# A change to a kernel

A Trainium2 kernel in raw Bass. Each change is traced through the code before it is run; then its result is given, and at the end why.

## The inputs

From the reference program:

~~~python
D_MODEL = 1024
BATCH = 1
SEQ = 1024
DEPTH = 2
DEC_BATCH = 8
DEC_SEQ = 4
PAST_LEN = 1024
PAGE_SIZE = 128
N_MIXERS = 2
N_SWA_LAYERS = (DEPTH + 1) // 2
N_MLA_LAYERS = DEPTH // 2
SWA_HEADS = 16
SWA_KV_HEADS = 4
SWA_GROUP = SWA_HEADS // SWA_KV_HEADS
SWA_HEAD_DIM = 64
WINDOW = 128
SWA_BLOCK = WINDOW
MLA_HEADS = 16
MLA_Q_LORA = 384
MLA_KV_LORA = 256
MLA_NOPE = 64
MLA_ROPE = 32
MLA_V = 64
MLA_Q_BLOCK = 128
ROPE_THETA = 10000.0
N_GROUPS = 8
EXPERTS_PER_GROUP = 8
N_EXPERTS = N_GROUPS * EXPERTS_PER_GROUP
TOP_K = 2
D_EXPERT = 256
MOE_BLOCK = 128
RMS_EPS = 1e-6
NEG_INF = -1e30
kernel_name = 'hybrid_swa_mla_hmoe_step'
~~~

The reference program's inputs, by name, type and shape:

~~~text
x_prompt: float32 [1, 1024, 1024]
x_sample: float32 [8, 4, 1024]
cache_swa_k: float32 [1, 8, 128, 4, 64]
cache_swa_v: float32 [1, 8, 128, 4, 64]
cache_mla_latent: float32 [1, 80, 128, 256]
cache_mla_krope: float32 [1, 80, 128, 32]
page_table: int32 [8, 8]
norm_attn: float32 [2, 1024]
norm_ffn: float32 [2, 1024]
norm_final: float32 [1024]
swa_w_qkv: float32 [1, 1024, 1536]
swa_b_qkv: float32 [1, 1536]
swa_sinks: float32 [1, 16]
swa_w_o: float32 [1, 1024, 1024]
swa_b_o: float32 [1, 1024]
mla_w_dqkv: float32 [1, 1024, 672]
mla_norm_q: float32 [1, 384]
mla_norm_kv: float32 [1, 256]
mla_w_uq: float32 [1, 384, 1536]
mla_w_uk: float32 [1, 256, 16, 64]
mla_w_uv: float32 [1, 256, 16, 64]
mla_w_o: float32 [1, 1024, 1024]
moe_w_group: float32 [2, 1024, 8]
moe_b_group: float32 [2, 8]
moe_w_expert: float32 [2, 1024, 64]
moe_b_expert: float32 [2, 64]
moe_w_gate: float32 [2, 64, 1024, 256]
moe_w_up: float32 [2, 64, 1024, 256]
moe_w_down: float32 [2, 64, 256, 1024]
~~~

## The kernel

This version passes the check below. Parts that the changes do not touch are left out, as marked.

~~~python
from contextlib import ExitStack
import numpy as np
import concourse.bass as bass
from concourse import mybir
F32 = mybir.dt.float32
I32 = mybir.dt.int32
ACT = mybir.ActivationFunctionType
ALU = mybir.AluOpType
AX = mybir.AxisListType
P = 128
D = 1024
SEQ = 1024
NB = 8
NT = 4
NS = NB * NT
# ... lines 16 to 19 left out
HEADS = 16
KVH = 4
GRP = HEADS // KVH
HD = 64
WIN = 128
QKV = (HEADS + 2 * KVH) * HD
KVW = KVH * HD
# ... lines 27 to 33 left out
PAGES = 8
# ... lines 35 to 37 left out
DE = 256
# ... lines 39 to 45 left out
NEG = -1e30
SLOPES = [2.0 ** (-8.0 * h / HEADS) for h in range(1, HEADS + 1)]
PAD_ROW = 4096
def shape_constants():
# ... lines 50 to 55 left out
    first = np.where(ok & (k >= WIN), -dist, NEG)
# ... lines 57 to 110 left out
    def __init__(self, eng, sem, per_tile=0):
        self.eng, self.sem, self.per_tile, self.base, self.n = eng, sem, per_tile, 0, 0
    def tile(self, t):
        self.base, self.n = t * self.per_tile, 0
    def link(self, ins):
        self.n += 1
        ins.then_inc(self.sem, 1)
        self.eng.wait_ge(self.sem, self.base + self.n)
# ... lines 119 to 122 left out
class Phase:
# ... lines 124 to 130 left out
    def sb(self, name, shape, dt=F32):
        return self.stack.enter_context(self.nc.sbuf_tensor(self.tag + name, shape, dt))
    def ps(self, name, shape, dt=F32):
        return self.stack.enter_context(self.nc.psum_tensor(self.tag + name, shape, dt))
# ... lines 135 to 139 left out
def swa_attention_phase(nc, io, dram, cst, space, outer):
    ident = cst["ident"]
    oT_all = space["oT"]
    PAIRS = HEADS // 2
    NU = PAIRS * PT
    with ExitStack() as stack:
# ... lines 146 to 154 left out
        vc = c.sb("vc", [P, NB, KVW])
# ... lines 156 to 158 left out
        ps_t = c.ps("ps_t", [P, 512])
        ps_q = c.ps("ps_q", [P, 512])
        ps_s = c.ps("ps_s", [P, 2, 2, 512])
        ps_p = c.ps("ps_p", [P, 4, P])
        ps_o = c.ps("ps_o", [P, 4, P])
        with ExitStack() as inner:
# ... lines 165 to 178 left out
            pT = c.sb("pT", [P, 2, 2, 2, 2, P])
            nm, den, tmp, esink = (c.sb(n, [P, HEADS]) for n in ("nm", "den", "tmp", "esink"))
# ... lines 181 to 192 left out
            pT_made, pT_done, o_made, o_done = (c.sem(n) for n in ("pT_made", "pT_done", "o_made", "o_done"))
            es_in, es_done, rden_done = c.sem("es_in"), c.sem("es_done"), c.sem("rden_done")
            chain, kv_out = c.sem("chain"), c.sem("kv_out")
            block = inner.enter_context(nc.Block(no_gpsimd_drain=True))
# ... lines 197 to 206 left out
            def _(eng):
# ... lines 208 to 243 left out
            def _(eng):
# ... lines 245 to 270 left out
            def _(eng):
# ... lines 272 to 287 left out
                def turned(key, t):
                    eng.wait_ge(t_made, rounds[key, t] + 1)
                    src = ps_t[:].rearrange("p (c j) -> p c j", c=4)
                    if key[0] == "r":
                        if t or key == "r1":
                            wait_if(eng, o_done, 2 * t + int(key[1]) - 1)
                        dst = rdB[:, int(key[1])]
                    elif key[0] == "k":
                        dst = kT[:, t % 3]
                    else:
                        a = 4 * int(key[1])
                        dst = hT[:, t % 2, a:a + 4] if key[0] == "h" else qT[:, t % 2, a:a + 4]
# ... lines 300 to 356 left out
            def _(eng):
# ... lines 358 to 377 left out
                def kv_parts(t):
# ... lines 379 to 384 left out
                    if t == PT - 1:
                        eng.tensor_tensor(klast[:, 0, :], ps_q[:, 0:KVW], bias[:, D:D + KVW], ALU.add).then_inc(klast_done, 1)
                    eng.tensor_tensor(v[:, t % 3, :], ps_q[:, KVW:], bias[:, D + KVW:], ALU.add).then_inc(kv_done, 1)
                    eng.tensor_tensor(kdup[:], k4(ps_q[:, 0:KVW]), k4(bias[:, D:D + KVW]), ALU.add).then_inc(kv_done, 1)
                def sample_out():
# ... lines 390 to 394 left out
                    eng.tensor_tensor(klast[0:NS, 1, :], ps_q[2 * NS:3 * NS, 0:KVW], bias[0:NS, D:D + KVW], ALU.add).then_inc(klast_done, 1)
                    eng.wait_ge(o_made, 4 * (PT - 2))
                    eng.tensor_tensor(v[0:NS, PT % 3, :], ps_q[2 * NS:3 * NS, KVW:], bias[0:NS, D + KVW:], ALU.add).then_inc(kv_done, 1)
                def recips(t, half):
# ... lines 399 to 405 left out
                    eng.tensor_copy(rdw[:, half], tmp[:, a:a + 8].unsqueeze(2).to_broadcast([P, 8, HD])).then_inc(rden_done, 1)
                def rows_out(t, half):
                    eng.wait_ge(t_done, rounds[f"r{half}", t] + 1)
                    eng.wait_ge(o_made, 4 * t + 2 * half + 2)
                    eng.tensor_tensor(oT_all[:, 4 * half:4 * half + 4, P * t:P * t + P], ps_o[:], rdB[:, half], ALU.mult).then_inc(o_done, 1)
# ... lines 411 to 419 left out
                for m in range(NU):
# ... lines 421 to 425 left out
                    for j in range(2):
                        eng.scalar_tensor_tensor(out=s[:, u, j, :], in0=dist[:, kind, :], scalar=SLOPES[2 * i + j],
                                                 in1=ps_s[:, u, j, 0:2 * WIN], op0=ALU.mult, op1=ALU.add).then_inc(chain, 1)
# ... lines 429 to 433 left out
                    eng.sem_inc(s_done, 1)
                    if i % 4 == 3:
                        a = 2 * i - 6
                        ch.link(eng.tensor_tensor(tmp[:, a:a + 8], nm[:, a:a + 8], sink[:, a:a + 8], ALU.add))
                        eng.sem_inc(es_in, 1)
# ... lines 439 to 459 left out
            def _(eng):
# ... lines 461 to 533 left out
                def values(n):
                    t, g = n // KVH, n % KVH
                    eng.wait_ge(pT_done, 2 * n + 2)
                    wait_if(eng, o_done, n // 2)
# ... lines 538 to 544 left out
                    ins.then_inc(o_made, 1)
# ... lines 546 to 562 left out
                for t in range(PT):
                    step = 0
                    for i in range(PAIRS):
# ... lines 566 to 573 left out
                        for _ in range(SHARE[i]):
# ... lines 575 to 592 left out
        swa_sample_attention(nc, io, dram, cst, oT_all, space["w_o"], stack, q, klast, v, sink, (kc, vc, sbias, owner, cache_in), ps_t, ps_q, ps_s, ps_p, ps_o)
def swa_sample_attention(nc, io, dram, cst, oT_all, w_o, stack, q, klast, v, sink, cached, ps_t, ps_q, ps_s, ps_p, ps_o):
    ident = cst["ident"]
    NK = WIN + NT
    kc, vc, bias, owner, cache_in = cached
    with ExitStack() as inner:
        c = Phase(nc, inner, "b_")
        vn = c.sb("vn", [NT, NB, KVW])
        sinkr = c.sb("sinkr", [P, 1])
        picked = c.sb("picked", [P, HEADS])
        qs = c.sb("qs", [P, NB, 2, 32])
        kT = c.sb("kT", [P, NB, 2, NK])
        s = c.sb("s", [P, NB, NK])
        nm, den, es, rden = (c.sb(n, [P, NB]) for n in ("nm", "den", "es", "rden"))
        pT = c.sb("pT", [P, NB, P])
        pnT = c.sb("pnT", [NT, NB, P])
        o = c.sb("o", [P, NB, HD])
        vn_in, outs, wo_in = c.sem("vn_in"), c.sem("outs"), c.sem("wo_in")
        (q_made, q_done, kn_done, kT_made, kT_done, s_made, nm_done, es_done, p_done, pT_made, pT_done, o_made, o_done, oT_made, copied,
         chain) = (c.sem(n) for n in ("q_made", "q_done", "kn_done", "kT_made", "kT_done", "s_made", "nm_done", "es_done", "p_done",
# ... lines 613 to 619 stand in the diff
                eng.dma_start(vn[:, b, :], v[NT * b:NT * b + NT, PT % 3, :]).then_inc(vn_in, 16)
            for n in range(2):
                for k in range(0, KC, 2):
                    cols = slice(512 * n, 512 * n + 512)
                    eng.dma_start(w_o[:, k:k + 2, cols], io["swa_w_o"][0].rearrange("(c p) n -> p c n", p=P)[:, k:k + 2, cols]).then_inc(wo_in, 16)
            for name, src, new in (("k", "cache_swa_k", klast[:, 1, :]), ("v", "cache_swa_v", v[:, PT % 3, :])):
                dst = io[f"o_swa_{name}_sample"][0].rearrange("b w g d -> b w (g d)")
                eng.dma_start(dst[:, 0:WIN - NT, :], io[src][0].rearrange("b w g d -> b w (g d)")[:, NT:, :]).then_inc(outs, 16)
                for b in range(NB):
                    eng.dma_start(dst[b, WIN - NT:, :], new[NT * b:NT * b + NT, :]).then_inc(outs, 16)
            eng.wait_ge(outs, 16 * 2 * (1 + NB))
            eng.wait_ge(wo_in, 16 * KC)
        @block.scalar
        def _(eng):
# ... lines 634 to 643 stand in the diff
            ch.link(eng.memset(qs[:], 0.0))
            eng.wait_ge(q_made, 1)
            for g in range(KVH):
                r = slice(HD * (g % 2), HD * (g % 2) + HD)
                src = flat[0:HD, NS * GRP * g:NS * GRP * (g + 1)].rearrange("p (j b t) -> p b j t", j=GRP, b=NB)
                eng.tensor_copy(qs[r, :, g // 2, 0:GRP * NT].rearrange("p b (j t) -> p b j t", j=GRP), src).then_inc(q_done, 1)
            eng.wait_ge(q_made, 2)
            for g in range(KVH):
                r = slice(HD * (g % 2), HD * (g % 2) + HD)
                src = ps_p[0:HD, 0, NS * g:NS * g + NS].rearrange("p (b t) -> p b t", b=NB)
# ... lines 654 to 660 stand in the diff
                eng.wait_ge(s_made, n + 1)
# ... lines 662 to 670 stand in the diff
                                (ps_t[:] if half else ps_p[:].rearrange("p a j -> p (a j)"))).then_inc(pT_done, 1)
                eng.tensor_copy(pnT[:, 4 * half:4 * half + 4].rearrange("p b r -> p (b r)"), (flat if half else ps_q[:])[0:NT]).then_inc(pT_done, 1)
# ... lines 673 to 692 stand in the diff
            for g in range(KVH):
                ins = eng.transpose(ps_p[0:HD, 0, NS * g:NS * g + NS], klast[0:NS, 1, HD * g:HD * g + HD], ident[0:NS, 0:NS])
            ins.then_inc(q_made, 1)
            eng.wait_ge(cache_in, 64)
            for n in range(4):
                for i in range(4):
                    ins = eng.transpose(banks[n][:, P * i:P * i + P], kc[:, 2 * n + i // 2, P * (i % 2):P * (i % 2) + P], ident[:])
                ins.then_inc(kT_made, 1)
            eng.wait_ge(q_done, KVH)
            eng.wait_ge(kn_done, KVH)
            for b in range(NB):
                if b % 3 == 0:
                    eng.wait_ge(kT_done, min(4, b // 2 + 2))
                a = (b % 3) * NK
                for g in range(KVH):
                    r = slice(HD * (g % 2), HD * (g % 2) + HD)
# ... lines 709 to 714 stand in the diff
                    eng.wait_ge(p_done, b + 1)
                    eng.transpose((ps_t[:] if half else ps_p[:].rearrange("p a j -> p (a j)"))[:, P * i:P * i + P], s[:, b, 0:WIN], ident[:])
                    ins = eng.transpose((flat if half else ps_q[:])[0:NT, P * i:P * i + P], s[:, b, WIN:], ident[:])
                ins.then_inc(pT_made, 1)
            eng.wait_ge(vn_in, 16 * NB)
# ... lines 720 to 733 stand in the diff
    ORDER = [0, PT] + list(range(1, PT))
    oT_all, xr, w_o, misc = space["oT"], space["xr"], space["w_o"], space["misc"]
    x = xr[:, 0:2 * D].rearrange("p (s d) -> p s d", s=2)
    gain = xr[:, 2 * D:3 * D]
    x1 = misc[:, 0:2 * D].rearrange("p (s d) -> p s d", s=2)
    b_out, junk = misc[:, 2 * D:3 * D], misc[:, 3 * D:4 * D]
    b_o = io["swa_b_o"]
    with ExitStack() as stack:
        c = Phase(nc, stack, f"m{layer}_")
        w = space["ring"]
        wr = c.sb("wr", [P, KC, NG + NE])
        b_r = c.sb("b_r", [P, NG + NE])
# ... lines 746 to 813 left out
        rows = lambda name: dram[name].rearrange("(t p) d -> t p d", p=P)
        prompt = io["x_prompt"][0].rearrange("(t p) d -> t p d", p=P)
        block = stack.enter_context(nc.Block(no_gpsimd_drain=True))
# ... lines 817 to 826 left out
        def _(eng):
            def load_gate_up(k):
                for s in range(2):
                    for n, src in enumerate((wg, wu)):
                        eng.dma_start(w[:, k % RING, s, n, :], src[2 * k + s]).then_inc(gu_in[k % RING], 16)
# ... lines 832 to 837 left out
            def load_x(i):
                t = ORDER[i]
                if layer:
                    src = rows("x_attn")[t]
                else:
                    src = dram["x0"] if t == PT else prompt[t]
                eng.dma_start(x[:, i % 2, :], src).then_inc(x_in[i % 2], 16)
            def overflow(j):
                for s in range(2):
                    e = eng.value_load(over_i[0:1, bass.ds(j + s * OVPAIRS, 1)], min_val=0, max_val=NE - 1)
                    for n, src in enumerate((wg, wu, wd)):
                        eng.dma_start(w[:, EPAIRS % RING, s, n, :], src[e]).then_inc(v_w_in, 16)
# ... lines 850 to 874 left out
        def _(eng):
            def gather(k):
                if k >= 3:
                    eng.wait_ge(xT_made, k - 2)
                eng.indirect_dma_start(out=xg[:, k % 3, :], out_offset=None, in_=dram["normed"],
                                       in_offset=bass.IndirectOffsetOnAxis(ap=toks_i[:, k:k + 1], axis=0),
                                       bounds_check=SEQ + NS - 1, oob_is_err=False).then_inc(xg_in[k % 3], 16)
            def gather_over(tok):
                eng.indirect_dma_start(out=xo[:], out_offset=None, in_=dram["normed"],
                                       in_offset=bass.IndirectOffsetOnAxis(ap=tok, axis=0),
                                       bounds_check=SEQ + NS - 1, oob_is_err=False).then_inc(v_x_in, 16)
            def overflow(j):
# ... lines 887 to 891 left out
                eng.indirect_dma_start(out=dram["expert_rows"], out_offset=bass.IndirectOffsetOnAxis(ap=row, axis=0),
                                       in_=y[:, 0, :], in_offset=None,
                                       bounds_check=2 * (SEQ + NS) - 1, oob_is_err=False).then_inc(v_y_out, 16)
# ... lines 895 to 906 left out
            for k in range(EPAIRS):
# ... lines 908 to 914 left out
                eng.indirect_dma_start(out=dram["expert_rows"], out_offset=bass.IndirectOffsetOnAxis(ap=rows_i[:, k:k + 1], axis=0),
                                       in_=y[:, k % 2, :], in_offset=None,
                                       bounds_check=2 * (SEQ + NS) - 1, oob_is_err=False).then_inc(y_out[k % 2], 16)
# ... lines 918 to 922 left out
        def _(eng):
# ... lines 924 to 931 left out
            def hoT_out(i):
                eng.wait_ge(hoT_made, i + 1)
                eng.copy(xT[:, 0], ps_x[:].rearrange("p (c j) -> p c j", c=KC)).then_inc(hoT_done, 1)
            for i, t in enumerate(ORDER):
# ... lines 936 to 944 left out
                eng.dma_start(rows("x_ffn")[t], x1[:, sl, :]).then_inc(x1_out[sl], 16)
# ... lines 946 to 948 left out
                eng.dma_start(rows("normed")[t], y[:, sl, :]).then_inc(h_out[sl], 16)
# ... lines 950 to 953 left out
            def xT_out(k):
# ... lines 955 to 957 left out
                eng.copy(xT[:, k % 2], ps_x[:].rearrange("p (c j) -> p c j", c=KC)).then_inc(xT_done, 1)
# ... lines 959 to 1000 left out
        def _(eng):
# ... lines 1002 to 1249 left out
        def _(eng):
# ... lines 1251 to 1314 left out
            def keep_busy(n):
                for _ in range(n):
                    eng.transpose(ps_v[:, 0:P], ident[:], ident[:])
# ... lines 1318 to 1404 left out
def mla_projection_phase(nc, io, dram, cst, gates, cT, krT, c_sample, w_uv, first, first_at, qT_out):
    ident = cst["ident"]
# ... lines 1407 to 1410 left out
    with ExitStack() as stack:
# ... lines 1412 to 1414 left out
        c.sb("first", [P, FIRST])
# ... lines 1416 to 1431 left out
        ps_t = c.ps("ps_t", [P, D])
        ps_a = c.ps("ps_a", [P, 2, 512])
# ... lines 1434 to 1443 left out
        rows = lambda name: dram[name].rearrange("(t p) d -> t p d", p=P)
# ... lines 1445 to 1450 left out
        block = stack.enter_context(nc.Block(no_gpsimd_drain=True))
        @block.sync
        def _(eng):
# ... lines 1454 to 1473 left out
        def _(eng):
# ... lines 1475 to 1488 left out
        def _(eng):
            eng.activation(table_row[:], cst["ones"][:, 0:1], ACT.Sqrt)
            qh = dram["q_heads"].rearrange("h d (t p) -> t d h p", p=P)
            def norm(i):
                sl = i % 2
                eng.wait_ge(x2_done, i + 1)
                eng.dma_start(rows("x_attn")[ORDER[i]], x[:, sl, :]).then_inc(x2_out[sl], 16)
# ... lines 1496 to 1499 left out
            def hT_out(i):
                eng.wait_ge(hT_made, i + 1)
                wait_if(eng, a_made, i)
                eng.copy(hT[:], ps_t[:].rearrange("p (c j) -> p c j", c=KC)).then_inc(hT_done, 1)
            def latents_in(i):
                eng.wait_ge(a_made, i + 1)
                wait_if(eng, c_done, i)
                if ORDER[i] == PT:
                    for j in range(4):
                        eng.copy(a[0:NS, CA * j:CA * j + CA], ps_a[NS * j:NS * j + NS, 0, 0:CA]).then_inc(a_done, 1)
                else:
                    eng.copy(a[:, 0:512], ps_a[:, 0, :]).then_inc(a_done, 1)
                    eng.copy(a[:, 512:DQ], ps_a[:, 1, 0:KB]).then_inc(a_done, 1)
# ... lines 1513 to 1521 left out
            def latents_out(i):
# ... lines 1523 to 1525 left out
                eng.copy(cqT[:, :, 0:r], ps_c[:, 0:QL].rearrange("p (c j) -> p c j", c=3)[:, :, 0:r]).then_inc(cT_done, 1)
                eng.copy(krT[NOPE:QD, place(i)], ps_c[0:ROPE, QL:QL + r]).then_inc(cT_done, 1)
                for k in range(2):
                    eng.copy(cT[:, k, place(i)], ps_a[:, 1, KB + P * k:KB + P * k + r]).then_inc(cT_done, 1)
# ... lines 1530 to 1538 left out
            def qT_copy(i, half):
# ... lines 1540 to 1543 left out
                eng.copy(qT[:, 8 * half:8 * half + 8, 0:r], ps_t[0:QD, :].rearrange("p (h j) -> p h j", h=8)[:, :, 0:r]).then_inc(qT_done, 1)
# ... lines 1545 to 1574 left out
        def _(eng):
# ... lines 1576 to 1590 left out
            def rotate(i, src, dst, heads, out_sem):
# ... lines 1592 to 1600 left out
                eng.sem_inc(out_sem, 1)
# ... lines 1602 to 1632 left out
        @block.tensor
        def _(eng):
            def h_turn(i):
                eng.wait_ge(h_done, i + 1)
                wait_if(eng, qT_done, 2 * i - 4)
                for k in range(KC):
                    ins = eng.transpose(ps_t[:, P * k:P * k + P], h[:, k::KC], ident[:])
                ins.then_inc(hT_made, 1)
            def latents(i, n):
# ... lines 1642 to 1646 left out
                for k in range(KC):
                    ins = eng.matmul(ps_a[:, n, 0:width], hT[:, k, :], w[:, k, 512 * n:512 * n + width], start=k == 0, stop=k == KC - 1)
                if n:
                    ins.then_inc(a_made, 1)
            def latents_sample(i):
                eng.wait_ge(hT_done, i + 1)
                eng.wait_ge(w_in, 32)
                for k in range(KC):
                    for j in range(4):
                        ins = eng.matmul(ps_a[NS * j:NS * j + NS, 0, 0:CA], hT[:, k, 0:NS], w[:, k, CA * j:CA * j + CA],
# ... lines 1657 to 1674 left out
            def c_turn(i):
                r, sl = count(i), i % 2
                eng.wait_ge(c_done, i + 1)
                eng.wait_ge(a_done, a_total(i))
                wait_if(eng, cT_done, 4 * i)
                for k in range(3):
                    eng.transpose(ps_c[:, P * k:P * k + r], cq[0:r, P * k:P * k + P], ident[0:r, 0:r])
                eng.transpose(ps_c[0:ROPE, QL:QL + r], kr[0:r, sl, :], ident[0:r, 0:r])
                for k in range(2):
                    ins = eng.transpose(ps_a[:, 1, KB + P * k:KB + P * k + r], ckv[0:r, sl, P * k:P * k + P], ident[0:r, 0:r])
                ins.then_inc(cT_made, 1)
            def q_turn(i, half):
                r = count(i)
                eng.wait_ge(qr_done, i + 1)
                eng.wait_ge(hT_done, min(i + 3, T))
                wait_if(eng, qT_done, 2 * i + half)
# ... lines 1691 to 1696 stand in the diff
                    latents_sample(i)
                else:
                    latents(i, 0)
                    if i >= 2:
                        q_turn(i - 2, 0)
                    latents(i, 1)
                if i >= 2:
                    q_turn(i - 2, 1)
                if i == 1:
                    eng.wait_ge(wq_in, 16 * 3)
                    queries_sample(0)
                elif i:
                    queries(i - 1, (0,))
                if i + 1 < T:
                    h_turn(i + 1)
                if i >= 2:
                    queries(i - 1, (1, 2))
                c_turn(i)
            queries(T - 1, (0,))
            q_turn(T - 2, 0)
# ... lines 1717 to 1724 stand in the diff
    UNITS = [(g, n, s) for g in range(2) for n in GROUPS[g] for s in range(2)]
# ... lines 1726 to 1732 stand in the diff
        return len([b for b in BIG if b < m])
    def blocks(n, a, b):
        if n >= 6:
            return slice(n - 6 + 2 * a, n - 6 + 2 * b - 1, 2)
        if n <= 1:
            return slice(16 + n + 2 * a, 16 + n + 2 * b - 1, 2)
        return slice(n - 2 + 4 * a, n - 2 + 4 * b - 3, 4)
    def bank(n, s):
        return 512 if n < 4 and s else 0
    def products(g):
        if g:
            return [[(4 * t + max(0, t - 2), 4 * t + 4, max(0, t - 2), t == 0, t == PT - 3)] for t in range(6)]
# ... lines 1745 to 1749 left out
    with ExitStack() as stack:
        c = Phase(nc, stack, "h_")
        v = c.sb("v", [P, PT, HEADS * HD])
        qT = c.sb("qT", [QD, 2, 2, SEQ])
        kT = c.sb("kT", [QD, 2, 2, SEQ])
        p = c.sb("p", [P, 2, SEQ])
        pT = [c.sb("pT0", [P, 2, 20, P]), c.sb("pT1", [P, 2, 24, P])]
        nm = c.sb("nm", [P, NU])
        den = c.sb("den", [P, 2, 4, 2])
        rden = c.sb("rden", [P, 2, 4, 2])
        rdw = c.sb("rdw", [P, 2, 4, 2, HD])
        rdB = c.sb("rdB", [P, 2, 512])
        ps_s = c.ps("ps_s", [P, 2, SEQ])
        ps_p = c.ps("ps_p", [P, SEQ])
# ... lines 1764 to 1766 left out
        (v_made, v_done, kn_made, kn_done, s_made, nm_done, p_done, pT_half, pT_made, pT_done, pT2_done, rden_done, rd_made, rd_done,
         chain) = (
            c.sem(n) for n in ("v_made", "v_done", "kn_made", "kn_done", "s_made", "nm_done", "p_done", "pT_half",
                               "pT_made", "pT_done", "pT2_done", "rden_done", "rd_made", "rd_done", "chain"))
        o_made, o_done = c.sems("o_made", 2), c.sems("o_done", 2)
        block = stack.enter_context(nc.Block())
        @block.sync
        def _(eng):
            eng.dma_start(wk[:], io["mla_w_uk"][0].rearrange("(c p) h d -> p c (h d)", p=P)).then_inc(wk_in, 16)
            for b in range(2):
                for s in range(2):
                    eng.dma_start(kT[NOPE:QD, b, s, :], krT[NOPE:QD, 0:SEQ]).then_inc(rot_in, 16)
            eng.wait_ge(qT_out, 16 * TILES)
            for cc in range(PAIRS):
                if cc >= 2:
                    eng.wait_ge(s_made, NU * (cc - 1))
                eng.dma_start(qT[:, cc % 2], dram["q_heads"][2 * cc:2 * cc + 2, :, 0:SEQ].rearrange("h d s -> d h s")).then_inc(q_in[cc % 2], 16)
                if cc == 1:
                    qh = dram["q_heads"]
                    for s in range(2):
                        eng.dma_start(ahead["qn"][NOPE * s:NOPE * s + NOPE], qh[s::2, 0:NOPE, SEQ:SEQ + NS].rearrange("h d r -> d h r")).then_inc(ahead_in, 16)
                        eng.dma_start(ahead["qr"][NOPE * s:NOPE * s + ROPE], qh[:, NOPE:QD, SEQ:SEQ + NS].rearrange("h d r -> d h r")).then_inc(ahead_in, 16)
# ... lines 1789 to 1791 left out
        @block.scalar
        def _(eng):
            for t in range(PT):
                eng.wait_ge(v_made, t + 1)
                eng.copy(v[:, t, :], ps_s[:, t % 2, :]).then_inc(v_done, 1)
            def keys_out(cc, half):
                cols = slice(512 * half, 512 * half + 512)
                eng.wait_ge(kn_made, 2 * cc + half + 1)
                eng.copy(kT[0:NOPE, cc % 2, 0, cols], ps_s[0:NOPE, half, 512:]).then_inc(kn_done, 1)
            def exps(m):
                g, n, s = UNITS[m % NU]
                width = P * (n + 1)
                eng.wait_ge(nm_done, m + 1)
# ... lines 1805 to 1810 left out
            def probs_out(m):
# ... lines 1812 to 1816 left out
                wait_if(eng, o_made[g], m // NU)
                b = min(n + 1, 4)
                at = bank(n, s)
                eng.copy(pT[g][:, s, blocks(n, 0, b), :], ps_p[:, at:at + P * b].rearrange("p (t j) -> p t j", j=P)).then_inc(pT_done, 1)
            def recips_out(r):
                eng.wait_ge(rd_made, r + 1)
                if r >= 2:
                    eng.wait_ge(o_done[r % 2], r // 2)
                eng.copy(rdB[:, r % 2, :], ps_s[:, 0, 512:]).then_inc(rd_done, 1)
# ... lines 1826 to 1840 left out
        @block.vector
        def _(eng):
            ch = Chain(eng, chain)
            def keys_out(cc, half):
                cols = slice(512 * half, 512 * half + 512)
                eng.wait_ge(kn_made, 2 * cc + half + 1)
                eng.tensor_copy(kT[0:NOPE, cc % 2, 1, cols], ps_s[NOPE:P, half, 512:]).then_inc(kn_done, 1)
            def probs_out(m):
# ... lines 1849 to 1852 left out
                wait_if(eng, o_made[g], m // NU)
                eng.tensor_copy(pT[g][:, s, blocks(n, 4, n + 1), :],
                                ps_p[:, 512:P * n + P].rearrange("p (t j) -> p t j", j=P)).then_inc(pT2_done, 1)
            def recips(r):
                eng.wait_ge(p_done, 8 * r + 8)
                wait_if(eng, rd_made, r - 1)
                ch.link(eng.reciprocal(rden[:, r % 2], den[:, r % 2]))
                eng.tensor_copy(rdw[:, r % 2], rden[:, r % 2].unsqueeze(3).to_broadcast([P, 4, 2, HD])).then_inc(rden_done, 1)
            def rows_out(r):
                cc, g = r // 2, r % 2
                eng.wait_ge(rd_done, r + 1)
                eng.wait_ge(o_made[g], cc + 1)
                if g:
                    eng.tensor_tensor(oT_all[:, cc, 2 * P:6 * P], ps_o[:, 1, :], rdB[:, 1, :], ALU.mult).then_inc(o_done[1], 1)
                else:
                    ch.link(eng.tensor_tensor(oT_all[:, cc, 6 * P:SEQ], ps_o[:, 0, 0:2 * P], rdB[:, 0, 0:2 * P], ALU.mult))
                    eng.tensor_tensor(oT_all[:, cc, 0:2 * P], ps_o[:, 0, 2 * P:], rdB[:, 0, 2 * P:], ALU.mult).then_inc(o_done[0], 1)
            keys_out(0, 0)
            keys_out(0, 1)
            for m in range(NU * PAIRS):
                cc, u = m // NU, m % NU
                g, n, s = UNITS[u]
                width = P * (n + 1)
                eng.wait_ge(s_made, m + 1)
                ch.link(eng.tensor_tensor(ps_s[:, m % 2, P * n:width], ps_s[:, m % 2, P * n:width], cst["causal"][:], ALU.add))
                eng.tensor_reduce(nm[:, u:u + 1], ps_s[:, m % 2, 0:width], AX.X, ALU.max, negate=True).then_inc(nm_done, 1)
                if m:
# ... lines 1880 to 1886 stand in the diff
                if u == 8 and cc:
                    rows_out(2 * cc - 1)
            probs_out(NU * PAIRS - 1)
            rows_out(2 * PAIRS - 2)
            recips(2 * PAIRS - 1)
            rows_out(2 * PAIRS - 1)
        @block.tensor
        def _(eng):
            for t in range(PT):
                if t >= 2:
                    eng.wait_ge(v_done, t - 1)
                for n in range(2):
                    for k in range(2):
                        ins = eng.matmul(ps_s[:, t % 2, 512 * n:512 * n + 512], cT[:, k, P * t:P * t + P], w_uv[:, k, 512 * n:512 * n + 512],
                                         start=k == 0, stop=k == 1)
                ins.then_inc(v_made, 1)
            def keys(cc, half):
                for k in range(2):
                    ins = eng.matmul(ps_s[:, half, 512:], wk[:, k, P * cc:P * cc + P], cT[:, k, 512 * half:512 * half + 512],
                                     start=k == 0, stop=k == 1)
                ins.then_inc(kn_made, 1)
            def scores(m):
# ... lines 1909 to 1921 left out
                for a in range(0, P * (n + 1), 512):
                    b = min(a + 512, P * (n + 1))
                    ins = eng.matmul(ps_s[:, m % 2, a:b], qT[:, cc % 2, s, P * n:P * n + P], kT[:, cc % 2, s, a:b], start=True, stop=True)
                ins.then_inc(s_made, 1)
            def turn(m):
                g, n, s = UNITS[m % NU]
                at = bank(n, s)
                after_small = m > 0 and UNITS[(m - 1) % NU][1] < 4
                eng.wait_ge(p_done, m + 1)
                if at:
# ... lines 1932 to 1936 left out
                for t in range(n + 1):
# ... lines 1938 to 1942 left out
                    ins = eng.transpose(ps_p[:, at + P * t:at + P * t + P], p[:, m % 2, P * t:P * t + P], ident[:])
                ins.then_inc(pT_made, 1)
            def recips_turn(r):
                eng.wait_ge(rden_done, r + 1)
                for i in range(4):
                    ins = eng.transpose(ps_s[:, 0, 512 + P * i:512 + P * i + P], rdw[:, r % 2, i].rearrange("p s d -> p (s d)"), ident[:])
                ins.then_inc(rd_made, 1)
            def values(r, i):
                cc, g = r // 2, r % 2
                if i == 0:
                    eng.wait_ge(pT_done, 8 * r + 8)
                    eng.wait_ge(pT2_done, bigs(8 * r + 8))
                    wait_if(eng, o_done[g], cc)
# ... lines 1956 to 1965 left out
                if i == 5:
                    ins.then_inc(o_made[g], 1)
# ... lines 1968 to 1992 left out
def mla_sample_phase(nc, io, dram, cst, cT, krT, c_sample, oT_all, w_uv, w_uk, ahead, w_o):
# ... lines 1994 to 1996 left out
    ident = cst["ident"]
# ... lines 1998 to 2002 left out
    with ExitStack() as stack:
# ... lines 2004 to 2017 left out
        nm, den, rden = (c.sb(n, [P, 3]) for n in ("nm", "den", "rden"))
        pT = c.sb("pT", [P, PAGES, P])
        pnT = c.sb("pnT", [NS, P])
        ol = c.sb("ol", [P, KVL])
        olT = c.sb("olT", [P, 2, HEADS, NB, NT])
        ps_a = c.ps("ps_a", [P, 2, 512])
        ps_s = c.ps("ps_s", [P, SEQ])
        ps_p = c.ps("ps_p", [P, SEQ])
# ... lines 2026 to 2029 left out
        (wT_made, wT0_done, wT1_done, ql_made, ql_done, t_made, tA_done, tD_done, s_made, sn_done, p_done, pT_made, pA_done, pD_done,
         o_made, o_done, oT_made, oT_done, y_made, y_done, chain, den_done) = (c.sem(n) for n in (
             "wT_made", "wT0_done", "wT1_done", "ql_made", "ql_done", "t_made", "tA_done", "tD_done", "s_made", "sn_done", "p_done",
             "pT_made", "pA_done", "pD_done", "o_made", "o_done", "oT_made", "oT_done", "y_made", "y_done", "chain", "den_done"))
        block = stack.enter_context(nc.Block(no_gpsimd_drain=True))
# ... lines 2035 to 2039 left out
        def load_pages(eng, odd, page_in):
            for b in range(NB):
# ... lines 2042 to 2045 left out
                if b >= 6:
                    eng.wait_ge(o_made, (b - 6) // 2 + 1)
# ... lines 2048 to 2051 left out
        def _(eng):
            load_pages(eng, 0, even_in)
        @block.gpsimd
        def _(eng):
            load_pages(eng, 1, odd_in)
        @block.scalar
        def _(eng):
# ... lines 2059 to 2061 left out
            def latents_out(i, groups):
                for g in groups:
                    j, k = g // 6, (g - 6 if g >= 6 else g)
                    eng.wait_ge(t_made, TURNED * i + g + 1)
                    eng.copy(cpT[:, j, :, 256 * k:256 * k + 256], ps_a[:, g % 2, :].rearrange("p (c j) -> p c j", c=2)).then_inc(tA_done, 1)
            eng.wait_ge(wT_made, 2)
            eng.copy(w_ukT[:, 4:8].rearrange("p h c j -> p (h c j)"), ps_p[:]).then_inc(wT1_done, 1)
            latents_out(0, (0, 1, 2, 3, 6, 7, 8, 9))
            for i in range(BP):
# ... lines 2071 to 2079 left out
                eng.activation(p[:, 0:SEQ], ps_s[:], ACT.Exp, bias=nm[:, 2:3], accum_out=den[:, 0:1]).then_inc(p_done, 1)
                eng.activation(p[:, SEQ:], sn[:], ACT.Exp, bias=nm[:, 2:3], accum_out=den[:, 1:2]).then_inc(p_done, 1)
                eng.wait_ge(pT_made, 2 * i + 1)
                wait_if(eng, o_made, i)
                eng.copy(pT[:, 0:4, :].rearrange("p a r -> p (a r)"), ps_p[:, 0:512]).then_inc(pA_done, 1)
# ... lines 2085 to 2088 left out
        def _(eng):
# ... lines 2090 to 2093 left out
            eng.tensor_copy(w_ukT[:, 0:4].rearrange("p h c j -> p (h c j)"), ps_a[:].rearrange("p a b -> p (a b)")).then_inc(wT0_done, 1)
# ... lines 2095 to 2098 left out
            for k in range(2):
                for s in range(2):
                    src = ps_s[:, 512 * s + 256 * k:512 * s + 256 * k + 256].rearrange("p (c b t) -> p c b t", c=HEADS // 2, b=NB)
                    ch.link(eng.tensor_copy(qlat[:, k].rearrange("p b (c s) t -> p s c b t", s=2)[:, s], src))
            eng.sem_inc(ql_done, 1)
            def rope_out(i):
                for half in range(2):
                    eng.wait_ge(t_made, TURNED * i + 5 + half)
                    eng.tensor_copy(rpT[:, 512 * half:512 * half + 512], ps_a[0:QD, half, :]).then_inc(tD_done, 1)
            rope_out(0)
            for i in range(BP):
# ... lines 2110 to 2114 left out
                eng.sem_inc(sn_done, 1)
# ... lines 2116 to 2133 left out
        def _(eng):
# ... lines 2135 to 2141 left out
            for cc in range(HEADS // 2):
                if cc == 4:
                    eng.wait_ge(wT1_done, 1)
                for k in range(2):
                    for s in range(2):
                        r = slice(NOPE * s, NOPE * s + NOPE)
                        at = 512 * s + 256 * k + NS * cc
# ... lines 2149 to 2233 left out
def final_phase(nc, io, dram, cst, gates, space):
    ident = cst["ident"]
    T = TILES
    count = lambda t: NS if t == PT else P
    with ExitStack() as stack:
# ... lines 2239 to 2248 left out
        block = stack.enter_context(nc.Block())
# ... lines 2250 to 2252 left out
        def _(eng):
# ... lines 2254 to 2256 left out
            for t in range(T):
                r = count(t)
                eng.wait_ge(y_done, t + 1)
                dst = io["o_y_sample"].rearrange("b t d -> (b t) d") if t == PT else prompt[t]
# ... lines 2261 to 2263 left out
        def _(eng):
# ... lines 2265 to 2272 left out
        def _(eng):
# ... lines 2274 to 2293 left out
        def _(eng):
# ... lines 2295 to 2311 left out
def reserve_rows(nc, outer, layer):
    right = lambda n, sh: outer.enter_context(nc.sbuf_tensor(n, sh, F32, side="right"))
    return {"oT": right(f"oT_all{layer}", [P, KC, ROWS])}
def reserve_projection(nc, outer, space, layer):
    space["w_o"] = outer.enter_context(nc.sbuf_tensor(f"w_o{layer}", [P, KC, D], F32, side="right"))
def reserve_norms(nc, outer, space, layer):
    right = lambda n, sh: outer.enter_context(nc.sbuf_tensor(n, sh, F32, side="right"))
# ... lines 2319 to 2327 left out
def reserve_ring(nc, outer, space, layer):
    outer.enter_context(nc.sbuf_tensor(f"first{layer}", [P, 2 * 3 * KC * DE], F32, side="right"))
# ... lines 2330 to 2336 left out
def build(nc, io):
    dram = {
        "x0": nc.dram_tensor("x0", (P, D), F32).ap(),
        "x_attn": nc.dram_tensor("x_attn", (ROWS, D), F32).ap(),
# ... lines 2341 to 2346 left out
    with ExitStack() as stack:
        c = Phase(nc, stack, "")
        cst = {
            "ident": c.sb("ident", [P, P]), "before": c.sb("before", [P, P]), "iota": c.sb("iota", [P, P]),
# ... lines 2351 to 2356 left out
        for layer in range(2):
            with ExitStack() as outer:
# ... lines 2359 to 2374 left out
                first, first_at = reserve_ring(nc, outer, space, layer)
# ... lines 2376 to 2398 left out
~~~

## The check

Each version is built for the chip and then run in the instruction-level simulator with its race detector on. The run must end, and the outputs must be finite and agree with the reference within bounds. A version can fail by a data race, a semaphore race, a deadlock, NaN or inf, wrong values, a read of memory that it has not written, or a refusal by the build. The simulator fills memory that was never written with NaN and refuses most reads of bytes that still belong to an earlier tile. The race detector takes semaphore waits and drains, with what follows from them, as order. Queue order serves between TensorE's matmuls and transposes, except in the row-tile case below; on another engine it does not order a compute instruction's write after an earlier compute instruction's read, whatever the distance. It also counts as data races, when nothing orders them, two engines on one PSUM bank and 32-partition quadrant, reads included; two matmuls from different row tiles of one tiling mode into one bank and quadrant; and two Pool instructions in which different Q7 cores both read or both write the same 16 partitions, the cores being counted from each operand's start partition. A wait on an engine's compute instruction covers its earlier compute instructions. Most reads of SBUF or PSUM bytes last written under another tensor's name are refused, padding included.

## Change 1, to the kernel above

~~~diff
--- before.py
+++ after.py
@@ -613,7 +613,14 @@
                                       "pT_made", "pT_done", "o_made", "o_done", "oT_made", "copied", "chain"))
         flat = ps_o[:].rearrange("p a j -> p (a j)")
         banks = [ps_s[:, n // 2, n % 2, :] for n in range(4)]
-        block = inner.enter_context(nc.Block())
+        rows = [banks[3 - half][:, 0:KVW].rearrange("p (b w) -> p b w", b=4) for half in range(2)]
+        def rows_out(copy, odd):
+            for j in range(2):
+                for cc in range(2):
+                    src = ps_p[HD * odd:HD * odd + HD].rearrange("p b (g r) -> p g b r", g=KVH)[:, :, :, 2 * NT * cc + NT * j:2 * NT * cc + NT * j + NT]
+                    dst = oT_all[HD * j:HD * j + HD, cc::2, SEQ:SEQ + NS].rearrange("p g (b o t) -> p o g b t", o=2, t=NT)[:, odd]
+                    copy(dst, src).then_inc(copied, 1)
+        block = inner.enter_context(nc.Block(no_gpsimd_drain=True))
         @block.sync
         def _(eng):
             for b in range(NB):
@@ -634,10 +641,12 @@
             for n in range(4):
                 eng.wait_ge(kT_made, n + 1)
                 eng.copy(kT[:, 2 * n:2 * n + 2, :, 0:WIN], banks[n].rearrange("p (b g w) -> p b g w", b=2, g=2)).then_inc(kT_done, 1)
-            eng.wait_ge(nm_done, 1)
             for b in range(NB):
+                eng.wait_ge(nm_done, b // 3 + 1)
                 eng.activation(s[:, b, :], s[:, b, :], ACT.Exp, bias=nm[:, b:b + 1], accum_out=den[:, b:b + 1]).then_inc(p_done, 1)
             eng.activation(es[:], es[:], ACT.Exp).then_inc(es_done, 1)
+            eng.wait_ge(oT_made, 1)
+            rows_out(eng.copy, 1)
         @block.vector
         def _(eng):
             ch = Chain(eng, chain)
@@ -654,7 +663,6 @@
                 eng.tensor_copy(kT[r, :, g // 2, WIN:], src).then_inc(kn_done, 1)
             ch.link(eng.tensor_tensor(picked[:], sink[:], owner[:], ALU.mult))
             ch.link(eng.tensor_reduce(sinkr[:], picked[:], AX.X, ALU.add))
-            ch.link(eng.memset(oT_all[:, :, SEQ + NS:], 0.0))
             for n in range(3):
                 nb = min(3, NB - 3 * n)
                 at = slice(3 * n, 3 * n + nb)
@@ -662,9 +670,10 @@
                 ch.link(eng.tensor_tensor(s[:, at, :], banks[n][:, 0:nb * NK].rearrange("p (b k) -> p b k", b=nb),
                                           bias[:].unsqueeze(1).to_broadcast([P, nb, NK]), ALU.add))
                 ch.link(eng.tensor_reduce(nm[:, at], s[:, at, :], AX.X, ALU.max, negate=True))
-            ch.link(eng.tensor_scalar(es[:], nm[:], sinkr[:], 0.0, ALU.add, ALU.min))
-            ch.link(eng.tensor_scalar(nm[:], es[:], sinkr[:], None, ALU.subtract))
-            eng.sem_inc(nm_done, 1)
+                ch.link(eng.tensor_scalar(es[:, at], nm[:, at], sinkr[:], 0.0, ALU.add, ALU.min))
+                ch.link(eng.tensor_scalar(nm[:, at], es[:, at], sinkr[:], None, ALU.subtract))
+                eng.sem_inc(nm_done, 1)
+            ch.link(eng.memset(oT_all[:, :, SEQ + NS:], 0.0))
             for half in range(2):
                 eng.wait_ge(pT_made, half + 1)
                 eng.tensor_copy(pT[:, 4 * half:4 * half + 4].rearrange("p b r -> p (b r)"),
@@ -673,20 +682,20 @@
             eng.wait_ge(es_done, 1)
             ch.link(eng.tensor_tensor(den[:], den[:], es[:], ALU.add))
             ch.link(eng.reciprocal(rden[:], den[:]))
-            eng.wait_ge(o_made, 1)
-            for g in range(KVH):
-                r = slice(32 * g, 32 * g + 32)
-                src = ps_s[r].rearrange("p x y (b w) -> p (x y b) w", b=2)[:, :, HD * g:HD * g + HD]
-                eng.tensor_tensor(o[r], src, rden[r].unsqueeze(2).to_broadcast([32, NB, HD]), ALU.mult).then_inc(o_done, 1)
+            for half in range(2):
+                at = slice(4 * half, 4 * half + 4)
+                eng.wait_ge(o_made, half + 1)
+                eng.tensor_tensor(o[:, at, :], rows[half], rden[:, at].unsqueeze(2).to_broadcast([P, 4, HD]), ALU.mult).then_inc(o_done, 1)
             eng.wait_ge(oT_made, 1)
-            for odd in range(2):
-                for j in range(2):
-                    for cc in range(2):
-                        src = ps_p[HD * odd:HD * odd + HD].rearrange("p b (g r) -> p g b r", g=KVH)[:, :, :, 2 * NT * cc + NT * j:2 * NT * cc + NT * j + NT]
-                        dst = oT_all[HD * j:HD * j + HD, cc::2, SEQ:SEQ + NS].rearrange("p g (b o t) -> p o g b t", o=2, t=NT)[:, odd]
-                        eng.tensor_copy(dst, src).then_inc(copied, 1)
+            rows_out(eng.tensor_copy, 0)
         @block.tensor
         def _(eng):
+            def keep_busy(n):
+                for _ in range(n):
+                    eng.transpose(ps_t[:, 0:P], ident[:], ident[:])
+            def o_turn(n):
+                eng.wait_ge(o_done, n // 2 + 1)
+                return eng.transpose(ps_p[:, n, :], o[:, 2 * n:2 * n + 2, :].rearrange("p b d -> p (b d)"), ident[:])
             for h in range(HEADS):
                 ins = eng.transpose(flat[0:HD, NS * h:NS * h + NS], q[0:NS, HD * h:HD * h + HD], ident[0:NS, 0:NS])
             ins.then_inc(q_made, 1)
@@ -709,6 +718,7 @@
                     ins = eng.matmul(banks[b // 3][32 * g:32 * g + 32, a:a + NK], qs[r, b, g // 2, :], kT[r, b, g // 2, :], start=True, stop=True)
                 if b in (2, 5, 7):
                     ins.then_inc(s_made, 1)
+            keep_busy(12)
             for half in range(2):
                 for i in range(4):
                     b = 4 * half + i
@@ -720,14 +730,16 @@
             for b in range(NB):
                 if b % 4 == 0:
                     eng.wait_ge(pT_done, b // 2 + 2)
-                out = banks[b // 2][:, KVW * (b % 2):KVW * (b % 2) + KVW]
-                eng.matmul(out, pT[:, b, :], vc[:, b, :], start=True, stop=False)
-                ins = eng.matmul(out, pnT[:, b, :], vn[:, b, :], start=False, stop=True)
-            ins.then_inc(o_made, 1)
-            eng.wait_ge(o_done, KVH)
-            for n in range(4):
-                ins = eng.transpose(ps_p[:, n, :], o[:, 2 * n:2 * n + 2, :].rearrange("p b d -> p (b d)"), ident[:])
-            ins.then_inc(oT_made, 1)
+                for mine, keys, first in ((pT, vc, True), (pnT, vn, False)):
+                    for g in range(KVH):
+                        ins = eng.matmul(rows[b // 4][32 * g:32 * g + 32, b % 4, :], mine[:, b, 32 * g:32 * g + 32], keys[:, b, HD * g:HD * g + HD],
+                                         start=first, stop=not first)
+                if b % 4 == 3:
+                    ins.then_inc(o_made, 1)
+            for n in range(3):
+                o_turn(n)
+            o_turn(3).then_inc(oT_made, 1)
+            keep_busy(8)
 def tail_phase(nc, io, dram, cst, layer, space, lg, gates):
     ident = cst["ident"]
     T = TILES
@@ -1691,6 +1703,10 @@
                 for hh in range(8):
                     ins = eng.transpose(ps_t[0:QD, P * hh:P * hh + r], q[0:r, 8 * half + hh, :], ident[0:r, 0:r])
                 ins.then_inc(qT_made, 1)
+            def keep_busy(n):
+                for _ in range(n):
+                    eng.transpose(ps_a[:, 0, 0:P], ident[:], ident[:])
+            keep_busy(24)
             h_turn(0)
             for i in range(T):
                 if ORDER[i] == PT:
@@ -1717,8 +1733,10 @@
             queries(T - 1, (1,))
             q_turn(T - 2, 1)
             queries(T - 1, (2,))
+            keep_busy(22)
             q_turn(T - 1, 0)
             q_turn(T - 1, 1)
+            keep_busy(14)
 def mla_prompt_phase(nc, io, dram, cst, cT, krT, oT_all, w_uv, wk, ahead, qT_out):
     GROUPS = ((7, 0, 6, 1), (5, 2, 4, 3))
     PLACE = {6: 0, 7: 1, 0: 2, 1: 3, 2: 0, 3: 1, 4: 2, 5: 3}
@@ -1726,7 +1744,7 @@
     NU = len(UNITS)
     PAIRS = HEADS // 2
     KEYS_AT, RD_AT = (8, 9), (4, 12)
-    VALUES_AT = (1, 2, 3, 4, 6, 7)
+    VALUES_AT = (0, 1, 2, 3, 4, 7)
     ident = cst["ident"]
     BIG = [m for m in range(NU * PAIRS) if UNITS[m % NU][1] >= 4]
     def bigs(m):
@@ -1880,7 +1898,7 @@
                     probs_out(m - 1)
                 if u - 1 in KEYS_AT and cc + 1 < PAIRS:
                     keys_out(cc + 1, KEYS_AT.index(u - 1))
-                if u % 8 == 2 and m > 2:
+                if u % 8 == 3 and m > 3:
                     recips(m // 8 - 1)
                 if u == 0 and cc:
                     rows_out(2 * cc - 2)
~~~

### Trace

1. Hunks, in order.
- H1: adds `rows` (half 0 is `banks[3]`, half 1 is `banks[2]`, columns 0:256 as [P,4,64]) and `rows_out` (reads `ps_p`, writes `oT_all`, increments `copied`). The block gets `no_gpsimd_drain=True`.
- H2: ScalarE waits on `nm_done` per batch, then waits on `oT_made` and runs `rows_out(eng.copy, 1)`.
- H3 and H4: `es` and `nm` are formed per group `n`; `nm_done` reaches 3; the `oT_all` memset moves later.
- H5: VectorE scales `o` per half (`o_made`, `o_done`), then runs `rows_out(eng.tensor_copy, 0)`.
- H6 and H7: TensorE `keep_busy` transposes into `ps_t[:, 0:P]`, 12 after the scores and 8 at the end. Value matmuls go per head group into `rows`. `o_turn` writes `ps_p[:, n, :]`.
- H8 and H9: the projection phase gets `keep_busy` into `ps_a[:, 0, 0:P]`, with counts 24, 22 and 14.
- H10 and H11: `VALUES_AT` changes; `recips` moves from `u % 8 == 2` to 3.

2. `nm_done`. Batches 0 to 2 wait for 1, batches 3 to 5 for 2, batches 6 and 7 for 3. Groups cover `at` = 0:3, 3:6, 6:8. Each `eng.sem_inc(nm_done, 1)` follows a `ch.link`, whose `wait_ge` holds the sequencer until the `nm` write has finished. While ScalarE works on `s[:, 0:3]`, VectorE writes `s[:, 3:6]`, which are disjoint SBUF bytes. The activation on `es[:]` sits after the wait for 3, so all of `es` is written. `eng.wait_ge(es_done, 1)` covers the earlier `den` accumulations. This part is ordered.

3. Moved memset. It writes `oT_all[:, :, SEQ + NS:]`, while both `rows_out` calls write `SEQ:SEQ + NS`. The columns do not overlap.

4. `keep_busy(12)` into `ps_t`. In this function the printed code uses `ps_t` next for the half 1 transposes, which follow in TensorE queue order. VectorE reads `ps_t` only after `pT_made` reaches 2, which covers the 12 earlier transposes. Could a reader from the previous block still be on `ps_t`? That block ends before this one starts, and GpSimd, the engine not drained there, has no PSUM access. Closed.

5. `keep_busy(8)` at the end. The last reader of `ps_t` is the half 1 `pT` copy, the third increment of `pT_done`. TensorE waits at b = 4 for `pT_done` of 4//2 + 2 = 4. That wait precedes the eight transposes, so the write follows the read.

6. Value matmuls into `rows`. Bank 3 was last read by ScalarE's copy that brings `kT_done` to 4; TensorE waits at b = 6 for min(4, 5) = 4. Bank 2 was last read by VectorE's group 2 add, linked before `nm_done` reaches 3, which precedes `p_done` 8, for which TensorE waits at b = 7 of the transposes. VectorE reads bank 3 after `o_made` 1 while TensorE writes bank 2 for b = 4 to 7, a different bank. Both writes are ordered after the old reads.

7. Accumulation bits. For one b, four `start=True` matmuls go to quadrants g = 0 to 3, then four without start add to the same columns. The Trainium skill, "PSUM — Partial Sum Buffer", states that a first matmul clears bits over its bank and only the quadrants it writes, and leaves data alone. So g = 1 does not disturb g = 0, and batch b + 1 clears bits of batch b only after that group is finished. Both operands start at partition 0 (`pT` with 128 rows, `pnT` with 4), as in the old pair. The arithmetic is partition 32g + r of `pT` columns against `vc` columns 64g:64g + 64, the block the old code picked out afterwards. Values agree.

8. `o_turn`. n = 0, 1 wait for `o_done` 1 (batches 0 to 3); n = 2, 3 wait for 2 (batches 4 to 7). The earlier reader of `ps_p`, the half 0 copy, is covered by `pT_done` 2. The old `wait_ge(o_done, KVH)` is gone with its four increments, so no wait is left unmet. `oT_made` rides on the last transpose, and matmuls complete in program order.

9. `rows_out` on two engines. `ps_p` is [P, 4, P] fp32, 2048 bytes a partition, one bank. With `odd` = 0 VectorE reads partitions 0:64, quadrants 0 and 1. With `odd` = 1 ScalarE reads partitions 64:128, quadrants 2 and 3. Do the two share a bank and quadrant? They share the bank only. The same skill page measures different quadrants of one bank as clean, and the check counts bank and quadrant together. On the write side, b splits as (b o t) with o = `odd`: VectorE writes columns SEQ + 8b + 0:4, ScalarE SEQ + 8b + 4:8, for b = 0 to 3. The bytes interleave but are disjoint. ScalarE may read PSUM and write SBUF; input and output starting 64 partitions apart also appear in `eng.copy(krT[NOPE:QD, ...], ps_c[0:ROPE, ...])`. The operands have three free dimensions [4,4,4]. `copied` still totals 8, and no printed line waits on it. The block has no GpSimd work of its own for that drain to cover.

10. Projection `keep_busy(24)` writes `ps_a` bank 0 before `h_turn(0)`; the latents matmuls that follow start with `start=k == 0`. No reader exists yet.

11. Projection `keep_busy(22)` and `(14)`. The printed reader of `ps_a[:, 0]` is `latents_in`, counted by `a_done`. `c_turn(T - 1)` waits `eng.wait_ge(a_done, a_total(i))` in the last loop trip, before both calls. `latents_out` reads `ps_a[:, 1]`, the other bank. The body of `queries` is left out, so its PSUM target is not printed. On the printed lines the writes are ordered.

12. `recips`. Old triggers m = 10, 18, ... 122 and new triggers m = 11, 19, ... 123 both give r = 0 to 14, with r = 15 after the loop. `recips(r)` waits `p_done` 8r + 8, long met. Is `den[:, r % 2]` overwritten first? Its next writer is unit 8r + 16, whose exp waits on `nm_done` from a VectorE step after the linked reciprocal at m = 8r + 11. For a cycle: `RD_AT = (4, 12)` places `recips_turn` at unit 8r + 12, needing `rden_done` r + 1. VectorE gives it at m = 8r + 11 after `s_made` 8r + 12 and `probs_out(8r + 10)`. It needs scores of 8r + 11 and the turn of 8r + 9, which lie ahead of unit 8r + 12 if the loop index counts scores or turns. The TensorE loop is left out.

13. `VALUES_AT`. `values(r, 0)` carries its own waits: `pT_done` 8r + 8, `pT2_done` `bigs(8r + 8)`, `o_done[g]` of cc. Moving it one slot earlier cannot skip them. ScalarE runs `probs_out(8r + 7)` at m = 8r + 8, after `nm_done` 8r + 9, which VectorE gives after `s_made` 8r + 9, so scores of that unit must be issued before slot 0's values. The order within the TensorE loop is not printed. `o_done[0]` comes at u = 0 and `o_done[1]` at u = 8, eight units before the next `values` of that group. The last entry stays 7, so `o_made` is timed as before.

14. Weighing. No printed line yields a fault. The riskiest new access is the simultaneous ScalarE and VectorE read of the single bank `ps_p`, closed by the slice `ps_p[HD * odd:HD * odd + HD]`, which keeps them in separate quadrants. The open risks are a wait cycle from steps 12 and 13 and the unprinted `queries` target in step 11. The forecast is a pass.

Verdict before the run: it passes the check (chance of passing: 66 in 100).

### Result

The version passed the check. It also gave the right result on a Trainium2 chip.

## Why change 1 passed

A near version failed with a data race:

~~~text
PsumBankConflict: PSUM bank conflict (core 0): DVE READ(a_ps_s) and the earlier PE WRITE(a_ps_s) both use PSUM bank 5, partitions 0-31, and nothing orders them: the earlier instruction is PE instruction #1097 and engine DVE is only synchronized with PE instructions through #1088.
Prior Instruction I-3770 :  PE Matmult out=[dt.float32@a_ps_s_set+1856:[[2048, 32], [1, 64]]] in=[dt.float32@a_vc_set+1280:[[2048, 128], [1, 64]], dt.float32@b_pT_set+640:[[1024, 128], [1, 32]]] start_tensor_calc=True stop_tensor_calc=False tile_size=(128, 32) tile_position=(0, 0) 
[cut]
~~~

From that version to this one:

~~~diff
--- before.py
+++ after.py
@@ -614,5 +614,5 @@
         flat = ps_o[:].rearrange("p a j -> p (a j)")
         banks = [ps_s[:, n // 2, n % 2, :] for n in range(4)]
-        rows = banks[3].rearrange("p (b w) -> p b w", b=NB)
+        rows = [banks[3 - half][:, 0:KVW].rearrange("p (b w) -> p b w", b=4) for half in range(2)]
         def rows_out(copy, odd):
             for j in range(2):
@@ -686,5 +686,5 @@
                 at = slice(4 * half, 4 * half + 4)
                 eng.wait_ge(o_made, half + 1)
-                eng.tensor_tensor(o[:, at, :], rows[:, at, :], rden[:, at].unsqueeze(2).to_broadcast([P, 4, HD]), ALU.mult).then_inc(o_done, 1)
+                eng.tensor_tensor(o[:, at, :], rows[half], rden[:, at].unsqueeze(2).to_broadcast([P, 4, HD]), ALU.mult).then_inc(o_done, 1)
             eng.wait_ge(oT_made, 1)
             rows_out(eng.tensor_copy, 0)
@@ -733,5 +733,5 @@
                 for mine, keys, first in ((pT, vc, True), (pnT, vn, False)):
                     for g in range(KVH):
-                        ins = eng.matmul(rows[32 * g:32 * g + 32, b, :], mine[:, b, 32 * g:32 * g + 32], keys[:, b, HD * g:HD * g + HD],
+                        ins = eng.matmul(rows[b // 4][32 * g:32 * g + 32, b % 4, :], mine[:, b, 32 * g:32 * g + 32], keys[:, b, HD * g:HD * g + HD],
                                          start=first, stop=not first)
                 if b % 4 == 3:
~~~

The change makes VectorE scale batches 0 to 3 after `o_made` reaches 1, while TensorE still runs the value matmuls of batches 4 to 7. This holds because `rows = [banks[3 - half][:, 0:KVW]...]` puts half 0 in `banks[3]` and half 1 in `banks[2]`. The read of `rows[half]` and the writes to `rows[b // 4]` that overlap in time therefore use different banks. The read of half 1 waits for `o_made` 2.

The near version packed all eight batches into `banks[3]`. The matmul in its message writes at offset 1856 = 3·512 + 5·64 of `ps_s` and reads `vc` at 1280 = 5·256: batch 5, group 0, partitions 0-31, PSUM bank 5. VectorE is synchronized only through #1088, likely the matmul carrying `o_made` 1; eight matmuls of batch 4 then make #1097 the first of batch 5. The read is `rows[:, at, :]` of half 0, the only VectorE read of `banks[3]` in this function that does not wait for `o_made` 2. It covers columns 0:256, which batch 5 does not write.

The rule is in the message and in the Trainium skill, "PSUM — Partial Sum Buffer": two engines may not use one bank and quadrant unordered, even on disjoint columns. That page says such a collision raises an error on trn2 and can return wrong data. The near version on a chip: not run.

The trace in hindsight. Step 6 decided it: VectorE reads `banks[3]` after `o_made` 1 while TensorE writes `banks[2]`. Step 14 ranked the two-engine read of `ps_p` as riskiest; the near run failed on the `rows` bank instead, which step 6 had closed. Step 10 rested on left-out lines for the start flag of `latents_sample`, step 11 on the bodies of `queries` and `a_total`, and steps 12 and 13 on the TensorE loop, with unit 8r + 12 for `recips_turn` a guess from `RD_AT`. The pass settles the open doubts for this run: no wait cycle, and no race from `keep_busy` on `ps_a`.

To carry over. When a change lets one engine read part of a PSUM result while TensorE still writes the rest, work out the bank and quadrant of each part. Disjoint columns of one bank and quadrant still collide, so each stage needs its own bank or quadrant, or a wait.
